# A change to a kernel

A Trainium2 kernel in Tile for eight cores. Each change is traced through the code before it is run; then its result is given, and at the end why.

## The inputs

From the reference program:

~~~python
D_MODEL = 1024
BATCH = 1
SEQ = 256
DEPTH = 2
RET_HEADS = 4
RET_QK_DIM = 128
RET_V_DIM = 256
RET_CHUNK = 128
SB_HEADS = 8
SB_HEAD_DIM = 128
SB_BLOCK = 128
D_FF = 4 * D_MODEL
ROPE_BASE = 10000.0
NORM_EPS = 1e-6
GN_EPS = 1e-5
RET_QK = RET_HEADS * RET_QK_DIM
RET_V = RET_HEADS * RET_V_DIM
SB_W = SB_HEADS * SB_HEAD_DIM
IN_SIZES = (RET_QK, RET_QK, RET_V, RET_V, SB_W, SB_W, SB_W, D_MODEL, D_MODEL)
D_IN = RET_QK * 2 + RET_V * 2 + SB_W * 3 + D_MODEL * 2
kernel_name = 'hybrid_retention_stickbreaking_gated'
_drawn_inputs = setup_float32
def setup_float32(seed: int = 0) -> dict:
    key = jax.random.key(0)
    ks = jax.random.split(key, 10)
    f32 = jnp.float32
    x = jax.random.normal(ks[0], (BATCH, SEQ, D_MODEL), f32)
    w_in = jax.random.normal(ks[1], (DEPTH, D_MODEL, D_IN), f32) * D_MODEL ** -0.5
    p_ret = jax.random.normal(ks[2], (DEPTH, RET_V, D_MODEL), f32) * RET_V ** -0.5
    p_sb = jax.random.normal(ks[3], (DEPTH, SB_W, D_MODEL), f32) * SB_W ** -0.5
    w_out = jax.random.normal(ks[4], (DEPTH, D_MODEL, D_MODEL), f32) * D_MODEL ** -0.5
    w_up = jax.random.normal(ks[5], (DEPTH, D_MODEL, D_FF), f32) * D_MODEL ** -0.5
    w_down = jax.random.normal(ks[6], (DEPTH, D_FF, D_MODEL), f32) * D_FF ** -0.5
    g_mix = 1.0 + 0.02 * jax.random.normal(ks[7], (DEPTH, D_MODEL), f32)
    g_mlp = 1.0 + 0.02 * jax.random.normal(ks[8], (DEPTH, D_MODEL), f32)
    g_final = 1.0 + 0.02 * jax.random.normal(ks[9], (D_MODEL,), f32)
    return {'x': x, 'w_in': w_in, 'p_ret': p_ret, 'p_sb': p_sb, 'w_out': w_out,
            'w_up': w_up, 'w_down': w_down, 'g_mix': g_mix, 'g_mlp': g_mlp,
            'g_final': g_final}
def setup_float32(seed=0):
    import zlib
    import numpy as np
    out = dict(_drawn_inputs(seed))
    spreads = {}
    factors = {'g_mix': 2.77, 'g_final': 8.088, 'g_mlp': 2.85}
    for name, (base, spread) in spreads.items():
        noise = np.random.default_rng([zlib.crc32(name.encode()), seed]).standard_normal(out[name].shape)
        drawn = base * np.exp(spread * noise) if base else spread * noise
        out[name] = __import__('jax').numpy.asarray(drawn.astype(out[name].dtype))
    for name, factor in factors.items():
        out[name] = (out[name] * factor).astype(out[name].dtype)
    return out
def setup_inputs():
    return {k: jnp.asarray(v).astype(jnp.bfloat16) for k, v in setup_float32(0).items()}
~~~

## The kernel

This version passes the check below. Parts that the changes do not touch are left out, as marked.

~~~python
# ... lines 1 to 3 stand in the diff
CORES = ("core_a", "core_b", "hbm")
D, S, T, NS, L = 1024, 256, 128, 2, 2
BF, F32, F32R = mybir.dt.bfloat16, mybir.dt.float32, mybir.dt.float32r
ACT = mybir.ActivationFunctionType
ALU = mybir.AluOpType
AX = mybir.AxisListType
ENG = mybir.EngineType
NEG = -1.0e30
def input_shard_spec():
    return {
        "x": (None, None, CORES),
        "p_ret": (None, None, CORES),
        "p_sb": (None, None, CORES),
        "w_out": (None, None, CORES),
        "w_up": (None, None, CORES),
# ... lines 19 to 23 left out
def const_tables():
    half = 64
    inv = 10000.0 ** (-np.arange(half, dtype=np.float64) / half)
    ang = np.arange(S, dtype=np.float64)[None, :] * inv[:, None]
    cos = np.concatenate([np.cos(ang), np.cos(ang)], 0)
    sin = np.concatenate([np.sin(ang), -np.sin(ang)], 0)
    rope = np.stack([cos, sin], 1).astype(np.float32)
    gam = 1.0 - 2.0 ** (-5.0 - np.arange(4, dtype=np.float64))
    s_i, t_i = np.arange(T)[:, None], np.arange(T)[None, :]
    dec = np.zeros((4, T, 2, T))
    for h in range(4):
        dec[h, :, 0] = gam[h] ** (T + t_i - s_i)
        dec[h, :, 1] = np.where(t_i >= s_i, gam[h] ** np.maximum(t_i - s_i, 0), 0.0)
    dec = (dec * 128.0 ** -0.5).astype(np.float32)
# ... lines 38 to 53 stand in the diff
            deps[self.writer[k]] = 1
        for k in w:
            if k in self.writer:
                deps[self.writer[k]] = 1
            for d in self.readers.get(k, ()):
                deps[d] = 1
        for k in r:
            self.readers.setdefault(k, []).append(i)
        for k in w:
# ... lines 63 to 70 stand in the diff
        succ = [[] for _ in ops]
        for i, o in enumerate(ops):
            for d in o["deps"]:
# ... lines 74 to 81 stand in the diff
        for i in range(n):
            if not left[i]:
                ready.setdefault(ops[i]["eng"], set()).add(i)
        free_at = {o["eng"]: 0.0 for o in ops}
# ... lines 86 to 91 stand in the diff
            for e, rs in ready.items():
                for i in rs:
                    t = max(free_at[e], ready_at[i])
                    a = ops[i]["alloc"]
                    if a and banks[a] <= 0:
                        later = sorted(x for x, tag in pending_free if tag == a)
# ... lines 98 to 104 stand in the diff
            (t, _), i = best
# ... lines 106 to 112 stand in the diff
                pending_free.append((end + o["lat"], tag))
# ... lines 114 to 134 stand in the diff
    GROUP = [list(range(8))]
    rope_np, dec_np, small_np = const_tables()
    rope_d = nc.inline_tensor(rope_np, name="rope_tab")
    dec_d = nc.inline_tensor(dec_np, name="decay_tab")
    small_d = nc.inline_tensor(small_np, name="small_tab")
    SYNC = mybir.DependencyInfo(mybir.DependencyClass.Sync, mybir.DependencyReason.SCHED_ONLY)
    plan = Plan()
    op = plan.op
    with tc.sbuf_pool(name="const", bufs=1) as cp, tc.sbuf_pool(name="wts", bufs=1) as wp, \
# ... lines 144 to 154 stand in the diff
        def sb(key, shape, dt=F32, bufs=2):
            V[key] = kp.tile(shape, dt, name="t_" + key[0], bufs=bufs)
# ... lines 157 to 182 stand in the diff
        W = [dict() for _ in range(L)]
        for l in range(L):
            for n in ("qs", "ks", "qr", "kr", "vs", "gr", "ga", "gb", "pr", "psb", "wo"):
                W[l][n] = wp.tile([T, 8, T], BF, name=f"w{n}{l}")
# ... lines 187 to 198 stand in the diff
                X["x", l, s] = xp.tile([T, 8, T], BF, name=f"agx{l}{s}")
                X["xs", l, s] = xp.tile([T, 8, 1], F32, name=f"agxs{l}{s}")
                X["a", l, s] = xp.tile([T, 8, 2 * T], BF, name=f"aga{l}{s}")
                X["m", l, s] = xp.tile([T, 8, T], BF, name=f"agm{l}{s}")
                X["h", l, s] = xp.tile([T, 8, T], BF, name=f"agh{l}{s}")
                X["hs", l, s] = xp.tile([T, 8, 1], F32, name=f"aghs{l}{s}")
                X["d", l, s] = xp.tile([T, 8, T], BF, name=f"a2a{l}{s}")
        for s in range(NS):
            X["f", 0, s] = xp.tile([T, 8, T + 2], BF, name=f"agf{s}")
        keys = list(X)
        with tc.collective(replica_groups=GROUP, shared_outs=[X[k][:] for k in keys], sems=len(keys)) as cc, \
                tc.manual_schedule(engines={ENG.PE, ENG.Activation, ENG.DVE, ENG.SP}):
            sem = {k: cc.sems[i] for i, k in enumerate(keys)}
# ... lines 212 to 262 stand in the diff
                        if alloc and half == 0:
# ... lines 264 to 270 stand in the diff
                   r=[("X",) + key], w=[tot])
                op("ACT", 0.19, lambda: nc.scalar.activation(sb(r, [T, 1])[:], V[tot][:], ACT.Ln, scale=1.0 / D, bias=eps[:, 0:1]), r=[tot], w=[r])
                op("ACT", 0.1, lambda: nc.scalar.activation(V[r][:], V[r][:], ACT.Exp, scale=-0.5), r=[r], w=[r])
# ... lines 274 to 280 stand in the diff
                sq, ps, st = ("sq", l, s), ("st", l, s), ("stc",) + key
                op("ACT", 0.2, lambda: nc.scalar.activation(sb(sq, [T, T], BF)[:], V[xf][:], ACT.Square), r=[xf], w=[sq])
                op("PE", 0.07, lambda: nc.tensor.matmul(psum(ps, "m", [T, 1])[:], lhsT=V[sq][:], rhs=ones_b[:], start=True, stop=True), r=[sq], w=[ps], alloc="m")
                op("DVE", 0.07, lambda: nc.vector.tensor_copy(sb(st, [T, 1])[:], V[ps][:]), r=[ps], w=[st], free=["m"])
# ... lines 285 to 291 stand in the diff
                    nc.scalar.activation(sb(("junk", s), [T, T])[:], x_tok[:, s, :], ACT.Square, accum_out=sb(st, [T, 1])[:])
                op("ACT", 0.4, sq, r=["x_tok"], w=[st])
                send(("xs", 0, s), st)
                op("ACT", act(T), lambda: nc.scalar.copy(sb(xr, [T, T], bufs=4)[:], V[ps][:]), r=[ps], w=[xr], free=["m"])
            def stage_mix(l, s):
                w, hT = W[l], X["x", l, s]
                blocks = list(range(s + 1))
                nb = s + 1
                K = lambda n, ss=s: (n, l, ss)
                tok = slice(s * T, (s + 1) * T)
                tot, rcol = norm_cols("x", ("x" + "s", l, s), l, s)
                op("DVE", 0.08, lambda: nc.vector.tensor_scalar(out=sb(K("epg"), [T, 1])[:], in0=V[tot][:], scalar1=1e-5 / D, scalar2=1e-11, op0=ALU.mult, op1=ALU.add), r=[tot], w=[K("epg")])
# ... lines 304 to 308 left out
                op("DVE", dve(T), lambda: nc.vector.tensor_copy(V[K("rb")][:, 1, :], V[rps][:]), r=[rps, K("rb")], w=[K("rb1")], free=["m"])
# ... lines 310 to 312 left out
                op("DVE", dve(2 * T, True), lambda: nc.vector.tensor_tensor(out=sb(K("r1"), [T, 2, T], BF)[:], in0=V[K("raw")][:], in1=rope[:, 0, tok].unsqueeze(1).to_broadcast([T, 2, T]), op=ALU.mult),
                   r=[K("raw"), "rope"], w=[K("r1")])
                def r2():
                    sb(K("r2"), [T, 2, T], BF)
                    for a, b in ((0, 64), (64, 0)):
                        nc.vector.tensor_tensor(out=V[K("r2")][a:a + 64], in0=V[K("raw")][b:b + 64], in1=rope[b:b + 64, 1, tok].unsqueeze(1).to_broadcast([64, 2, T]), op=ALU.mult)
                op("DVE", 2 * dve(2 * T, True), r2, r=[K("raw"), "rope"], w=[K("r2")])
                op("DVE", dve(2 * T, True), lambda: nc.vector.tensor_tensor(out=sb(K("rot"), [T, 2, T], BF, bufs=4)[:], in0=V[K("r1")][:], in1=V[K("r2")][:], op=ALU.add),
                   r=[K("r1"), K("r2")], w=[K("rot")])
                proj(K("qks"), 0, l, s, "qs", alloc="p", shape=[T, 2, T])
                proj(K("qks"), 1, l, s, "ks")
                op("DVE", dve(2 * T), lambda: nc.vector.tensor_tensor(out=sb(K("qk"), [T, 2, T], BF, bufs=4)[:], in0=V[K("qks")][:], in1=V[K("rb")][:], op=ALU.mult),
                   r=[K("qks"), K("rb"), K("rb1")], w=[K("qk")], free=["p"])
                def vmm(j, half):
                    def go():
                        if j == 0 and half == 0:
                            psum(K("vps"), "p", [T, 3 * T])
                        n, c0, c1 = ("vs", 0, T) if j == 0 else ("vr", T, 3 * T)
                        for k in range(4 * half, 4 * half + 4):
                            nc.tensor.matmul(V[K("vps")][:, c0:c1], lhsT=hT[:, k, :], rhs=w[n][:, k, :], start=(k == 0), stop=(k == 7))
# ... lines 333 to 339 stand in the diff
                    for b in blocks:
                        nc.tensor.matmul(ps[:, b, :], lhsT=V[K("rot", b)][:, 1, :], rhs=V[K("rot")][:, 0, :], start=True, stop=True)
                op("PE", nb * MM, scores, r=[K("rot", b) for b in blocks], w=[K("sc")], alloc="a")
                def scale_scores():
                    sb(K("scd"), [T, 2, T], BF)
                    for b in blocks:
                        nc.vector.scalar_tensor_tensor(out=V[K("scd")][:, b, :], in0=V[K("sc")][:, b, :], scalar=V["rcolx", l, b][:], in1=decay[:, 1 - s + b, :], op0=ALU.mult, op1=ALU.mult)
                op("DVE", nb * dve(T), scale_scores, r=[K("sc"), "decay"] + [("rcolx", l, b) for b in blocks], w=[K("scd")], free=["a"])
                def ret():
                    ps = psum(K("ret"), "a", [T, 2 * T])
                    for b in blocks:
                        nc.tensor.matmul(ps[:], lhsT=V[K("scd")][:, b, :], rhs=V[K("v", b)][:, T:3 * T], start=(b == 0), stop=(b == s))
                op("PE", nb * 2 * MM, ret, r=[K("scd")] + [K("v", b) for b in blocks], w=[K("ret")], alloc="a")
                op("DVE", 0.34, lambda: nc.vector.bn_stats(out=sb(K("bst"), [T, 6])[:], in_=V[K("ret")][:]), r=[K("ret")], w=[K("bst")])
                op("DVE", 0.07, lambda: nc.vector.bn_aggr(out=sb(K("mv"), [T, 2])[:], in_=V[K("bst")][:]), r=[K("bst")], w=[K("mv")])
                op("ACT", 0.19, lambda: nc.scalar.activation(sb(K("gn"), [T, 1])[:], V[K("mv")][:, 1:2], ACT.Ln, bias=V[K("epg")][:]), r=[K("mv"), K("epg")], w=[K("gn")])
                op("ACT", 0.1, lambda: nc.scalar.activation(V[K("gn")][:], V[K("gn")][:], ACT.Exp, scale=-0.5), r=[K("gn")], w=[K("gn")])
                op("DVE", 0.32, lambda: nc.vector.tensor_scalar(out=sb(K("nrm"), [T, T], BF)[:], in0=V[K("ret")][:, bass.ds(vhalf, T)], scalar1=V[K("mv")][:, 0:1], scalar2=V[K("gn")][:], op0=ALU.subtract, op1=ALU.mult),
                   r=[K("ret"), K("mv"), K("gn")], w=[K("nrm")], free=["a"])
                op("PE", 0.07, lambda: nc.tensor.transpose(psum(K("nt"), "m", [T, T], BF)[:], V[K("nrm")][:], ident), r=[K("nrm")], w=[K("nt")], alloc="m")
                def zmm():
                    z = psum(K("z"), "a", [T, 2, T])
# ... lines 362 to 368 stand in the diff
                op("ACT", act(nb * T), lambda: nc.scalar.activation(V[az][:, 0:nb, :], V[az][:, 0:nb, :], ACT.Ln, bias=1.0), r=[az], w=[az])
                op("DVE", dve(nb * T), lambda: nc.vector.scalar_tensor_tensor(out=sb(K("sp"), [T, 2, T], F32R)[:, 0:nb, :], in0=V[K("z")][:, 0:nb, :], scalar=0.0, in1=V[az][:, 0:nb, :], op0=ALU.max, op1=ALU.add),
                   r=[K("z"), az], w=[K("sp")])
                def cum():
                    z, sp = V[K("z")], V[K("sp")]
                    for b in blocks:
                        nc.tensor.matmul(z[:, b, :], lhsT=tri, rhs=sp[:, b, :], start=False, stop=True, skip_group_check=True)
                        if b < s:
                            nc.tensor.matmul(z[:, b, :], lhsT=neg1, rhs=sp[:, s, :], start=False, stop=True, skip_group_check=True)
                op("PE", (2 * nb - 1) * 2 * MM, cum, r=[K("sp"), "smallr"], w=[K("z")])
                op("ACT", act(nb * T), lambda: nc.scalar.activation(sb(K("wT"), [T, 2, T], BF)[:, 0:nb, :], V[K("z")][:, 0:nb, :], ACT.Exp), r=[K("z")], w=[K("wT")], free=["a"])
                def pv():
                    ps = psum(K("sbp"), "m", [T, T])
                    for b in blocks:
                        nc.tensor.matmul(ps[:], lhsT=V[K("v", b)][:, 0:T], rhs=V[K("wT")][:, b, :], start=(b == 0), stop=(b == s))
                op("PE", nb * MM, pv, r=[K("wT")] + [K("v", b) for b in blocks], w=[K("sbp")], alloc="m")
                mix = K("mix")
                op("ACT", act(T), lambda: nc.scalar.copy(sb(mix, [T, 2 * T], BF)[:, T:2 * T], V[K("sbp")][:]), r=[K("sbp")], w=[mix], free=["m"])
                for j, n in enumerate(("gr", "ga", "gb")):
                    proj(K("gps"), j, l, s, n, alloc="p" if j == 0 else None, shape=[T, 3, T])
                op("DVE", dve(3 * T), lambda: nc.vector.tensor_tensor(out=sb(K("gx"), [T, 3, T])[:], in0=V[K("gps")][:], in1=V[K("rb")][:, 1, :].unsqueeze(1).to_broadcast([T, 3, T]), op=ALU.mult),
                   r=[K("gps"), K("rb1")], w=[K("gx")], free=["p"])
                sg = K("sg")
                op("ACT", act(3 * T), lambda: nc.scalar.activation(sb(sg, [T, 3, T])[:], V[K("gx")][:], ACT.Exp, scale=-1.0), r=[K("gx")], w=[sg])
                op("ACT", act(3 * T), lambda: nc.scalar.activation(V[sg][:], V[sg][:], ACT.Ln, bias=1.0), r=[sg], w=[sg])
                op("ACT", act(3 * T), lambda: nc.scalar.activation(V[sg][:], V[sg][:], ACT.Exp, scale=-1.0), r=[sg], w=[sg])
                op("DVE", dve(T), lambda: nc.vector.tensor_tensor(out=sb(K("silu"), [T, T])[:], in0=V[K("gx")][:, 0, :], in1=V[sg][:, 0, :], op=ALU.mult), r=[K("gx"), sg], w=[K("silu")])
# ... lines 396 to 409 stand in the diff
                for j, n in enumerate(("psb", "pr")):
                    jj = 1 - j
                    for half in range(2):
                        def go(jj=jj, n=n, half=half, first=(j == half == 0)):
                            if first:
                                psum(K("bp"), "m", [T, 2, T])
                            for k in range(4 * half, 4 * half + 4):
                                nc.tensor.matmul(V[K("bp")][:, jj, :], lhsT=w[n][:, k, :], rhs=a[:, k, jj * T:(jj + 1) * T], start=(k == 0), stop=(k == 7))
                        op("PE", 4 * MM, go, r=[("w", n, l), ("X", "a", l, s)], w=[K("bp")], alloc="m" if j == half == 0 else None)
                op("DVE", dve(2 * T), lambda: nc.vector.tensor_tensor(out=sb(K("m2"), [T, 2, T])[:], in0=V[K("bp")][:], in1=V[K("sg")][:, 1:3, :], op=ALU.mult), r=[K("bp"), K("sg")], w=[K("m2")], free=["m"])
                op("DVE", dve(T), lambda: nc.vector.tensor_tensor(out=sb(K("mg"), [T, T], BF)[:], in0=V[K("m2")][:, 0, :], in1=V[K("m2")][:, 1, :], op=ALU.add), r=[K("m2")], w=[K("mg")])
                send(("m", l, s), K("mg"))
            def stage_out(l, s):
                w, m = W[l], X["m", l, s]
                K = lambda n: (n, l, s)
                xr, xn = ("xres", 2 * l, s), ("xres", 2 * l + 1, s)
                op("ACT", act(T, 1), lambda: nc.scalar.mul(sb(K("xgp"), [T, T])[:], V[xr][:], g_mlp[l]), r=[xr, "gall"], w=[K("xgp")])
                for half in range(2):
                    def go(half=half):
# ... lines 429 to 433 left out
                op("DVE", dve(T), lambda: nc.vector.scalar_tensor_tensor(out=sb(K("xg"), [T, T], BF)[:], in0=V[K("op")][:], scalar=g_mlp[l], in1=V[K("xgp")][:], op0=ALU.mult, op1=ALU.add), r=[K("op"), K("xgp")], w=[K("xg")])
                send(("h", l, s), K("xg"))
                op("DVE", dve(T), lambda: nc.vector.tensor_tensor(out=sb(xn, [T, T], bufs=4)[:], in0=V[K("op")][:], in1=V[xr][:], op=ALU.add), r=[K("op"), xr], w=[xn], free=["m"])
                stat_feature_major(xn, ("hs", l, s), l, s)
            def stage_mlp(l, s):
                w, h = W[l], X["h", l, s]
                K = lambda n: (n, l, s)
                xr = ("xres", 2 * l + 1, s)
                for g in range(2):
                    kk = ("up", l, s, g)
                    for kh in range(2):
                        for j in range(2):
                            def go(g=g, kh=kh, j=j, kk=kk):
                                if kh == j == 0:
                                    psum(kk, "p", [T, 2, T])
# ... lines 449 to 455 stand in the diff
                part = K("part")
                for hh in range(2):
                    dp = ("dp", l, s, hh)
                    if l < L - 1:
                        for g in range(2):
                            for c in range(4):
                                def go(hh=hh, c=c, g=g, dp=dp):
                                    if c == 0 and g == 0:
                                        psum(dp, "p", [T, 4, T])
# ... lines 465 to 478 stand in the diff
                        op("DVE", dve(4 * T), lambda dp=dp: nc.vector.tensor_copy(V[part][:, 4:8, :], V[dp][:]), r=[dp, part], w=[K("part2")], free=["p"])
                V_alias(K("part2"), part)
                send(("d", l, s), K("part2"), a2a=True)
                tot, rcol = norm_cols("h", ("hs", l, s), l, s)
                r2 = K("r2c")
                op("DVE", 0.07, lambda: nc.vector.tensor_tensor(out=sb(r2, [T, 1])[:], in0=V[rcol][:], in1=V[rcol][:], op=ALU.mult), r=[rcol], w=[r2])
                if l < L - 1:
                    rps = norm_rows("h", r2, l, s)
                    op("ACT", act(T), lambda: nc.scalar.copy(sb(K("rr"), [T, T])[:], V[rps][:]), r=[rps], w=[K("rr")])
# ... lines 488 to 494 stand in the diff
                d = X["d", l, s]
                sm = K("sum")
                xr, xn = ("xres", 2 * l + 1, s), ("xres", 2 * l + 2, s)
                def go():
# ... lines 499 to 505 stand in the diff
                    send(("x", l + 1, s), K("xg2"))
                    op("DVE", dve(T), lambda: nc.vector.tensor_tensor(out=sb(K("t2"), [T, T])[:], in0=V[sm][:], in1=V[K("rr")][:], op=ALU.mult), r=[sm, K("rr")], w=[K("t2")], free=["m"])
                    op("DVE", dve(T), lambda: nc.vector.tensor_tensor(out=sb(xn, [T, T], bufs=4)[:], in0=V[K("t2")][:], in1=V[xr][:], op=ALU.add), r=[K("t2"), xr], w=[xn])
                    stat_feature_major(xn, ("xs", l + 1, s), l + 10, s)
                else:
                    xf, pay, st = K("xf"), K("pay"), K("stf")
                    op("DVE", dve(T), lambda: nc.vector.scalar_tensor_tensor(out=sb(xf, [T, T])[:], in0=V[sm][:], scalar=V[K("r2c")][:], in1=V[K("xt")][:], op0=ALU.mult, op1=ALU.add), r=[sm, K("r2c"), K("xt")], w=[xf], free=["m"])
                    op("ACT", 0.4, lambda: nc.scalar.activation(sb(("junk", s), [T, T])[:], V[xf][:], ACT.Square, accum_out=sb(st, [T, 1])[:]), r=[xf], w=[st])
                    op("DVE", dve(T), lambda: nc.vector.tensor_tensor(out=sb(pay, [T, T + 2], BF)[:, 0:T], in0=V[xf][:], in1=gfin_b[:], op=ALU.mult), r=[xf, "gfin"], w=[pay])
                    def fin():
                        nc.vector.tensor_copy(V[pay][:, T:T + 1], V[st][:])
                        nc.vector.tensor_tensor(out=V[pay][:, T + 1:T + 2], in0=V[st][:], in1=V[pay][:, T:T + 1], op=ALU.subtract)
                    op("DVE", 0.3, fin, r=[st, pay], w=[pay])
                    send(("f", 0, s), pay)
            def stage_final(s):
                f = X["f", 0, s]
                tot, r, o = ("totf", s), ("rcolf", s), ("o", s)
                op("DVE", 0.1, lambda: nc.vector.tensor_reduce(out=sb(tot, [T, 1])[:], in_=f[:, :, T:T + 2], axis=AX.XY, op=ALU.add), r=[("X", "f", 0, s)], w=[tot])
                op("ACT", 0.19, lambda: nc.scalar.activation(sb(r, [T, 1])[:], V[tot][:], ACT.Ln, scale=1.0 / D, bias=eps[:, 0:1]), r=[tot], w=[r])
# ... lines 525 to 539 stand in the diff
~~~

## The check

Each version is built for the chip and then run in the instruction-level simulator with its race detector on. The run must end, and the outputs must be finite and agree with the reference within bounds. A version can fail by a data race, a semaphore race, a deadlock, NaN or inf, wrong values, a read of memory that it has not written, or a refusal by the build. The simulator fills memory that was never written with NaN and refuses most reads of bytes that still belong to an earlier tile. Tile gives a tile its slot at its first write; tiles of one tag take their slots in the order in which the code first writes them, while other ready work may be reordered; a deadlock over slots is found when the kernel is built. The race detector takes semaphore waits and drains, with what follows from them, as order. Queue order serves between TensorE's matmuls and transposes, except in the row-tile case below; on another engine it does not order a compute instruction's write after an earlier compute instruction's read, whatever the distance. It also counts as data races, when nothing orders them, two engines on one PSUM bank and 32-partition quadrant, reads included; two matmuls from different row tiles of one tiling mode into one bank and quadrant; and two Pool instructions in which different Q7 cores both read or both write the same 16 partitions, the cores being counted from each operand's start partition. A wait on an engine's compute instruction covers its earlier compute instructions. Most reads of SBUF or PSUM bytes last written under another tensor's name are refused, padding included.

## Change 1, to the kernel above

~~~diff
--- before.py
+++ after.py
@@ -1,3 +1,4 @@
+import ml_dtypes
 import numpy as np
 import concourse.bass as bass
 from concourse import mybir
@@ -38,16 +39,16 @@
     ident = np.eye(T)
     mask = np.where(s_i >= t_i, NEG, 0.0)
     tri = np.where(s_i >= t_i, -1.0, 0.0)
-    neg1 = -np.ones((T, T))
-    small = np.stack([ident, mask, tri, neg1], 1).astype(np.float32)
-    return rope, dec, small
+    small = np.stack([ident, mask, tri], 1)
+    return rope.astype(ml_dtypes.bfloat16), dec, small.astype(ml_dtypes.bfloat16)
 class Plan:
     LAT = 0.16
     def __init__(self):
         self.ops = []
         self.writer = {}
         self.readers = {}
-    def op(self, eng, dur, fn=None, r=(), w=(), alloc=None, free=(), lat=None):
+        self.at = None
+    def op(self, eng, dur, fn=None, r=(), w=(), alloc=None, free=(), lat=None, load=False):
         i = len(self.ops)
         deps = {}
         for k in r:
@@ -63,8 +64,12 @@
             self.writer[k] = i
             self.readers[k] = []
         self.ops.append(dict(eng=eng, dur=dur, fn=fn, deps=[d for d in deps if d != i], alloc=alloc,
-                             free=free, lat=self.LAT if lat is None else lat))
+                             free=free, lat=self.LAT if lat is None else lat, load=load, at=self.at))
         return i
+    def edge(self, a, b):
+        if a["eng"] == b["eng"]:
+            return LOAD_ISSUE if a["load"] and b["load"] else (0.0 if a["eng"] != "DMA" else a["lat"])
+        return a["lat"]
     def schedule(self, banks, bias):
         ops = self.ops
         n = len(ops)
@@ -74,8 +79,8 @@
                 succ[d].append(i)
         path = [0.0] * n
         for i in reversed(range(n)):
-            path[i] = ops[i]["dur"] + max([path[j] + ops[i]["lat"] for j in succ[i]], default=0.0)
-        prio = [path[i] + bias(i) for i in range(n)]
+            path[i] = ops[i]["dur"] + max([path[j] + self.edge(ops[i], ops[j]) for j in succ[i]], default=0.0)
+        prio = [path[i] + bias(ops[i]["at"]) for i in range(n)]
         left = [len(o["deps"]) for o in ops]
         ready_at = [0.0] * n
         ready = {}
@@ -86,6 +91,7 @@
         banks = dict(banks)
         pending_free = []
         order = []
+        busy = {}
         done = 0
         while done < n:
             best = None
@@ -98,7 +104,7 @@
                         if len(later) < 1 - banks[a]:
                             continue
                         t = max(t, later[-banks[a]])
-                    key = (t, -prio[i])
+                    key = (t, ready_at[i] if e == "DMA" else -prio[i])
                     if best is None or key < best[0]:
                         best = (key, i)
             assert best is not None, "no operation can run: too few PSUM banks"
@@ -106,7 +112,13 @@
             o = ops[i]
             if o["alloc"]:
                 banks[o["alloc"]] -= 1
-            end = t + o["dur"]
+            dur = o["dur"]
+            if o["eng"] == "PE":
+                tick = int(t / TICK)
+                if busy.get(tick - 1, 0.0) < 0.37 * TICK:
+                    dur *= COLD
+                busy[tick] = busy.get(tick, 0.0) + dur
+            end = t + dur
             free_at[o["eng"]] = end
             ready[o["eng"]].discard(i)
             for tag in o["free"]:
@@ -114,21 +126,24 @@
             for x in [x for x in pending_free if x[0] <= t]:
                 banks[x[1]] += 1
                 pending_free.remove(x)
-            order.append((t, len(order), i))
+            order.append((t, len(order), i, end))
             for j in succ[i]:
                 left[j] -= 1
-                same = ops[j]["eng"] == o["eng"] == "PE"
-                ready_at[j] = max(ready_at[j], end + (0.0 if same else o["lat"]))
+                ready_at[j] = max(ready_at[j], end + self.edge(o, ops[j]))
                 if not left[j]:
                     ready.setdefault(ops[j]["eng"], set()).add(j)
             done += 1
-        self.makespan = max(free_at.values())
-        return [i for _, _, i in sorted(order)]
+        self.makespan = max(x[3] for x in order)
+        self.times = sorted(order)
+        return [x[2] for x in self.times]
+TICK, COLD, LOAD_ISSUE, FLIGHT = 3.413, 1.6, 1.95, 4
 MM = 0.066
+def BIAS(at):
+    return 0.0
 def dve(n, fast=False):
     return 0.065 + n / (1920.0 if fast else 960.0)
 def act(n, ptr=0):
-    return 0.1 + n * 0.000833 + 0.093 * ptr
+    return 0.065 + n * 0.000833 + 0.093 * ptr
 def kernel(tc, ins, outs):
     nc = tc.nc
     out = outs[0]
@@ -144,11 +159,16 @@
             tc.sbuf_pool(name="xch", bufs=1) as xp, tc.sbuf_pool(name="work", bufs=2) as kp, \
             tc.psum_pool(name="ps", bufs=1) as pp:
         nc.scalar.preload_act_table_set("natural_log_exp_and_others")
-        pid = nc.sync.partition_id()
         vpid = nc.vector.partition_id()
         vhalf = nc.s_assert_within(vpid - (vpid // 2) * 2, 0, 1) * T
         BANKS = {"p": 4, "a": 2, "m": 2}
-        V = {}
+        aliases = {}
+        class Values(dict):
+            def __missing__(self, k):
+                return self[aliases[k]]
+        V = Values()
+        def V_alias(new, old):
+            aliases[new] = old
         def psum(key, tag, shape, dt=F32):
             V[key] = pp.tile(shape, dt, tag=tag, name="ps_" + key[0], bufs=BANKS[tag])
             return V[key]
@@ -157,26 +177,27 @@
             return V[key]
         x_tok = cp.tile([T, NS, T], BF, name="x_tok")
         nc.sync.dma_start(out=x_tok[:], in_=ins["x"][0].rearrange("(t p) n -> p t n", p=T))
+        small = cp.tile([T, 3, T], BF, name="small")
+        nc.sync.dma_start(out=small[:], in_=small_d[:, :, :])
         gtmp = cp.tile([T, 4], BF, name="gtmp")
         nc.sync.dma_start(out=gtmp[:, 0:2], in_=ins["g_mix"].rearrange("l p -> p l"))
         nc.sync.dma_start(out=gtmp[:, 2:4], in_=ins["g_mlp"].rearrange("l p -> p l"))
-        small = cp.tile([T, 4, T], F32, name="small")
-        nc.scalar.dma_start(out=small[:], in_=small_d[:, :, :])
-        eps = cp.tile([T, 2], F32, name="eps")
-        nc.vector.memset(eps[:, 0:1], 1e-6)
+        eps = cp.tile([T, 1], F32, name="eps")
+        nc.vector.memset(eps[:], 1e-6)
         ones_f = cp.tile([T, T], F32, name="ones_f")
         nc.vector.memset(ones_f[:], 1.0)
+        neg_f = cp.tile([T, T], F32, name="neg_f")
+        nc.vector.memset(neg_f[:], -1.0)
         ones_b = cp.tile([T, 1], BF, name="ones_b")
         nc.vector.memset(ones_b[:], 1.0)
-        smallb = cp.tile([T, 2, T], BF, name="smallb")
+        ident_t = cp.tile([T, T], F32, name="ident_f")
+        ident_f = ident_t[:]
         smallr = cp.tile([T, 2, T], F32R, name="smallr")
         gall = cp.tile([T, 4], F32, name="gall")
-        ident_f = small[:, 0, :]
-        ident, mask = (smallb[:, i, :] for i in range(2))
+        ident, mask = (small[:, i, :] for i in range(2))
         tri, neg1 = (smallr[:, i, :] for i in range(2))
         g_mix = [gall[:, l:l + 1] for l in range(L)]
         g_mlp = [gall[:, 2 + l:3 + l] for l in range(L)]
-        rope_f = cp.tile([T, 2, S], F32, name="rope_f")
         rope = cp.tile([T, 2, S], BF, name="rope")
         decay = cp.tile([T, 2, T], F32, name="decay")
         gfin_b = cp.tile([T, T], BF, name="gfin_b")
@@ -187,12 +208,15 @@
             W[l]["vr"] = wp.tile([T, 8, 2 * T], BF, name=f"wvr{l}")
             W[l]["up"] = wp.tile([T, 8, 512], BF, name=f"wup{l}")
             W[l]["dn"] = wp.tile([T, 4, D], BF, name=f"wdn{l}")
-        head = pid // 2
-        offs = {
-            "qs": 3072 + pid * 128, "ks": 4096 + pid * 128, "vs": 5120 + pid * 128,
-            "qr": head * 128, "kr": 512 + head * 128, "vr": 1024 + head * 256,
-            "gr": 2048 + pid * 128, "ga": 6144 + pid * 128, "gb": 7168 + pid * 128,
-        }
+        offs = {}
+        def read_index():
+            pid = nc.sync.partition_id()
+            head = pid // 2
+            offs.update({
+                "qs": 3072 + pid * 128, "ks": 4096 + pid * 128, "vs": 5120 + pid * 128,
+                "qr": head * 128, "kr": 512 + head * 128, "vr": 1024 + head * 256,
+                "gr": 2048 + pid * 128, "ga": 6144 + pid * 128, "gb": 7168 + pid * 128, "head": head,
+            })
         X = {}
         for l in range(L):
             for s in range(NS):
@@ -212,51 +236,68 @@
             SEND_US = {"x": 0.73, "xs": 0.02, "a": 1.46, "m": 0.73, "h": 0.73, "hs": 0.02, "d": 0.73, "f": 0.75}
             def send(key, src_key, a2a=False):
                 def go():
-                    dst = X[key]
-                    pat = dict(rearrange="R p S f -> S p R f") if a2a else dict(repeat="R p f -> S p R f")
-                    inc = cc.remote_dma_broadcast_einops(dst[:], V[src_key][:], remote_sem=sem[key], **pat)
+                    dst, src = X[key], V[src_key]
+                    if a2a:
+                        inc = cc.remote_dma_broadcast_einops(dst[:], src[:], remote_sem=sem[key], rearrange="R p S f -> S p R f")
+                    elif key[0] in "am":
+                        inc = cc.remote_dma_broadcast_einops(
+                            dst[:].rearrange("(r a) k f -> r a k f", r=8), src[:].rearrange("(a k) f -> a k f", k=8), remote_sem=sem[key], repeat="R a k f -> S R a k f")
+                    else:
+                        inc = cc.remote_dma_broadcast_einops(dst[:], src[:], remote_sem=sem[key], repeat="R p f -> S p R f")
                     cc.wait_inc(sem[key], inc, acquire=[dst[:]])
                 op("POOL", 0.06, go, r=[src_key], w=[("trig",) + key], lat=0.38)
                 op("DMA", SEND_US[key[0]], None, r=[("trig",) + key], w=[("X",) + key], lat=0.2)
             queue = []
             def load(key, us, dst, src):
+                i = load.n
+                load.n += 1
                 def go():
-                    ld = nc.sync.dma_start(out=dst, in_=src)
-                    if len(queue) >= 2:
-                        tc.add_manual_dep(ld.ins, queue[-2].ins.name, SYNC, reason="two loads in flight")
+                    if not offs and i >= 2:
+                        read_index()
+                    ld = nc.sync.dma_start(out=dst(), in_=src())
+                    if i >= FLIGHT:
+                        tc.add_manual_dep(ld.ins, queue[i - FLIGHT].ins.name, SYNC, reason="loads in flight")
                     queue.append(ld)
-                op("DMA", us, go, r=[], w=[key, "load order"], lat=0.2)
+                op("DMA", us, go, r=[("ld", i - FLIGHT)] if i >= FLIGHT else ["head loads"], w=[key, ("ld", i)], lat=0.9, load=True)
+            load.n = 0
             def load_in(l, n):
                 wd = 256 if n == "vr" else 128
-                src = ins["w_in"][l].rearrange("(k p) n -> p k n", p=T)[:, :, bass.ds(offs[n], wd)]
-                load(("w", n, l), 1.46 if wd == 128 else 1.56, W[l][n][:], src)
-            def load_rest(l):
-                for n, a in (("pr", "p_ret"), ("psb", "p_sb"), ("wo", "w_out")):
-                    load(("w", n, l), 1.46, W[l][n][:], ins[a][l].rearrange("(k p) n -> p k n", p=T))
-                src = ins["w_up"][l].rearrange("(k p) n -> p k n", p=T)
                 for h in range(2):
-                    load(("w", "up", l, h), 1.58, W[l]["up"][:, 4 * h:4 * h + 4, :], src[:, 4 * h:4 * h + 4, :])
-                src = ins["w_down"][l].rearrange("(k p) n -> p k n", p=T)
-                for h in range(2):
-                    load(("w", "dn", l, h), 1.58, W[l]["dn"][:, 2 * h:2 * h + 2, :], src[:, 2 * h:2 * h + 2, :])
-            op("DMA", 2.2, None, w=["x_tok", "gtmp", "small"], lat=0.2)
-            for n in ("qr", "kr", "qs", "ks"):
+                    load(("w", n, l, h), 0.73 if wd == 128 else 0.78, lambda h=h: W[l][n][:, 4 * h:4 * h + 4, :],
+                         lambda h=h: ins["w_in"][l].rearrange("(k p) n -> p k n", p=T)[:, 4 * h:4 * h + 4, bass.ds(offs[n], wd)])
+            def load_sq(l, n):
+                a = {"pr": "p_ret", "psb": "p_sb", "wo": "w_out"}[n]
+                load(("w", n, l), 0.73, lambda: W[l][n][:], lambda: ins[a][l].rearrange("(p k) n -> p k n", p=T))
+            def load_mlp(l):
+                for n, a, step in (("up", "w_up", 2), ("dn", "w_down", 1)):
+                    for h in range(4):
+                        load(("w", n, l, h), 0.78, lambda n=n, h=h, step=step: W[l][n][:, step * h:step * (h + 1), :],
+                             lambda a=a, h=h, step=step: ins[a][l].rearrange("(k p) n -> p k n", p=T)[:, step * h:step * (h + 1), :])
+            op("DMA", 0.9, None, w=["x_tok", "gtmp", "small", "head loads"], lat=0.9)
+            load_sq(0, "psb")
+            load_sq(0, "pr")
+            for n in ("qs", "ks"):
                 load_in(0, n)
-            load("rope_f", 0.76, rope_f[:], rope_d[:, :, :])
-            load("decay", 0.37, decay[:], dec_d[bass.ds(head, 1), :, :, :].rearrange("o s b t -> (o s) b t"))
-            for n in ("vr", "vs", "gr", "ga", "gb"):
+            load("rope", 0.37, lambda: rope[:], lambda: rope_d[:, :, :])
+            for n in ("qr", "kr"):
                 load_in(0, n)
-            load_rest(0)
-            for n in ("qr", "kr", "qs", "ks", "vr", "vs", "gr", "ga", "gb"):
+            load("decay", 0.37, lambda: decay[:], lambda: dec_d[bass.ds(offs["head"], 1), :, :, :].rearrange("o s b t -> (o s) b t"))
+            for n in ("vs", "vr", "gr", "ga", "gb"):
+                load_in(0, n)
+            load_sq(0, "wo")
+            load_mlp(0)
+            for n in ("qs", "ks", "qr", "kr", "vs", "vr", "gr", "ga", "gb"):
                 load_in(1, n)
-            load("gfin", 0.2, gfin_b[:], ins["g_final"][:].partition_broadcast(T))
-            load_rest(1)
-            op("DVE", 0.3, lambda: nc.vector.tensor_copy(smallb[:], small[:, 0:2, :]), r=["small"], w=["smallb"])
+            for n in ("psb", "pr", "wo"):
+                load_sq(1, n)
+            load_mlp(1)
+            load("gfin", 0.2, lambda: gfin_b[:], lambda: ins["g_final"][:].partition_broadcast(T))
             op("DVE", 0.07, lambda: nc.vector.tensor_copy(gall[:], gtmp[:]), r=["gtmp"], w=["gall"])
-            op("DVE", 0.3, lambda: nc.vector.tensor_copy(smallr[:], small[:, 2:4, :]), r=["small"], w=["smallr"])
-            op("DVE", 0.6, lambda: nc.vector.tensor_copy(rope[:], rope_f[:]), r=["rope_f"], w=["rope"])
-            def mms(key, outs_, n_groups, step, wkeys, rkeys, first_alloc=None, extra_r=()):
-                pass
+            op("DVE", 0.2, lambda: nc.vector.tensor_copy(ident_f, ident), r=["small"], w=["ident_f"])
+            def round_tables():
+                nc.vector.tensor_copy(tri, small[:, 2, :])
+                nc.vector.tensor_copy(neg1, neg_f[:])
+            op("DVE", 0.3, round_tables, r=["small"], w=["smallr"])
             def proj(key, j, l, s, n, alloc=None, shape=None):
                 for half in range(2):
                     def go(half=half):
@@ -264,7 +305,7 @@
                             psum(key, alloc, shape)
                         for k in range(4 * half, 4 * half + 4):
                             nc.tensor.matmul(V[key][:, j, :], lhsT=W[l][n][:, k, :], rhs=X["x", l, s][:, k, :], start=(k == 0), stop=(k == 7))
-                    op("PE", 4 * MM, go, r=[("w", n, l), ("X", "x", l, s)], w=[key], alloc=alloc if half == 0 else None)
+                    op("PE", 4 * MM, go, r=[("w", n, l, half), ("X", "x", l, s)], w=[key], alloc=alloc if half == 0 else None)
             def norm_cols(tag, key, l, s):
                 tot, r = ("tot" + tag, l, s), ("rcol" + tag, l, s)
                 op("DVE", 0.08, lambda: nc.vector.tensor_reduce(out=sb(tot, [T, 1])[:], in_=X[key][:].rearrange("p r o -> p (r o)"), axis=AX.X, op=ALU.add),
@@ -274,7 +315,7 @@
                 return tot, r
             def norm_rows(tag, r, l, s):
                 dg, ps = ("diag" + tag, l, s), ("rb" + tag, l, s)
-                op("DVE", 0.2, lambda: nc.vector.tensor_scalar(out=sb(dg, [T, T])[:], in0=ident_f, scalar1=V[r][:], scalar2=None, op0=ALU.mult), r=[r, "small"], w=[dg])
+                op("DVE", 0.2, lambda: nc.vector.tensor_scalar(out=sb(dg, [T, T])[:], in0=ident_f, scalar1=V[r][:], scalar2=None, op0=ALU.mult), r=[r, "ident_f"], w=[dg])
                 op("PE", 0.22, lambda: nc.tensor.matmul(psum(ps, "m", [T, T])[:], lhsT=ones_f[:], rhs=V[dg][:], start=True, stop=True), r=[dg], w=[ps], alloc="m")
                 return ps
             def stat_feature_major(xf, key, l, s):
@@ -285,7 +326,7 @@
                 send(key, st)
             def stage_input(s):
                 ps, xg, st, xr = ("xin", s), ("xg", -1, s), ("stc", -1, s), ("xres", 0, s)
-                op("PE", 0.1, lambda: nc.tensor.transpose(psum(ps, "m", [T, T], BF)[:], x_tok[:, s, :], ident), r=["x_tok", "smallb"], w=[ps], alloc="m")
+                op("PE", 0.1, lambda: nc.tensor.transpose(psum(ps, "m", [T, T], BF)[:], x_tok[:, s, :], ident), r=["x_tok", "small"], w=[ps], alloc="m")
                 op("DVE", dve(T), lambda: nc.vector.tensor_scalar(out=sb(xg, [T, T], BF)[:], in0=V[ps][:], scalar1=g_mix[0], scalar2=None, op0=ALU.mult), r=[ps, "gall"], w=[xg])
                 send(("x", 0, s), xg)
                 def sq():
@@ -333,7 +374,7 @@
                     return go
                 for j, n in ((0, "vs"), (1, "vr")):
                     for half in range(2):
-                        op("PE", 4 * MM * (1 + j), vmm(j, half), r=[("w", n, l), ("X", "x", l, s)], w=[K("vps")], alloc="p" if j == half == 0 else None)
+                        op("PE", 4 * MM * (1 + j), vmm(j, half), r=[("w", n, l, half), ("X", "x", l, s)], w=[K("vps")], alloc="p" if j == half == 0 else None)
                 op("ACT", act(3 * T, 1), lambda: nc.scalar.activation(sb(K("v"), [T, 3 * T], BF, bufs=4)[:], V[K("vps")][:], ACT.Copy, scale=V[rcol][:]), r=[K("vps"), rcol], w=[K("v")], free=["p"])
                 def scores():
                     ps = psum(K("sc"), "a", [T, 2, T])
@@ -362,7 +403,7 @@
                     for b in blocks:
                         nc.tensor.matmul(z[:, b, :], lhsT=V[K("qk", b)][:, 1, :], rhs=V[K("qk")][:, 0, :], start=(b == 0), stop=False, skip_group_check=True)
                     nc.tensor.matmul(z[:, s, :], lhsT=ident, rhs=mask, start=False, stop=True, skip_group_check=True)
-                op("PE", (nb + 1) * MM, zmm, r=[K("qk", b) for b in blocks] + ["smallb"], w=[K("z")], alloc="a")
+                op("PE", (nb + 1) * MM, zmm, r=[K("qk", b) for b in blocks] + ["small"], w=[K("z")], alloc="a")
                 az = K("az")
                 op("ACT", act(nb * T), lambda: nc.scalar.activation(sb(az, [T, 2, T])[:, 0:nb, :], V[K("z")][:, 0:nb, :], ACT.Abs), r=[K("z")], w=[az])
                 op("ACT", act(nb * T), lambda: nc.scalar.activation(V[az][:, 0:nb, :], V[az][:, 0:nb, :], ACT.Exp, scale=-1.0), r=[az], w=[az])
@@ -396,14 +437,6 @@
                 op("DVE", dve(T), lambda: nc.vector.tensor_tensor(out=V[mix][:, 0:T], in0=V[K("nt")][:], in1=V[K("silu")][:], op=ALU.mult), r=[K("nt"), K("silu"), mix], w=[K("mix2")], free=["m"])
                 V_alias(K("mix2"), mix)
                 send(("a", l, s), K("mix2"))
-            def V_alias(new, old):
-                aliases[new] = old
-            aliases = {}
-            _get = V.__class__.__getitem__
-            class Values(dict):
-                def __missing__(self, k):
-                    return self[aliases[k]]
-            V = Values()
             def stage_branch(l, s):
                 w, a = W[l], X["a", l, s]
                 K = lambda n: (n, l, s)
@@ -449,7 +482,7 @@
                                 for k in range(4 * kh, 4 * kh + 4):
                                     c = 2 * g + j
                                     nc.tensor.matmul(V[kk][:, j, :], lhsT=w["up"][:, k, c * T:(c + 1) * T], rhs=h[:, k, :], start=(k == 0 and j == 0), stop=(k == 7), skip_group_check=True)
-                            op("PE", 4 * MM, go, r=[("w", "up", l, kh), ("X", "h", l, s)], w=[kk], alloc="p" if kh == j == 0 else None)
+                            op("PE", 4 * MM, go, r=[("w", "up", l, 2 * kh), ("w", "up", l, 2 * kh + 1), ("X", "h", l, s)], w=[kk], alloc="p" if kh == j == 0 else None)
                     rl, u = ("rl", l, s, g), ("u", l, s, g)
                     op("ACT", act(2 * T), lambda rl=rl, kk=kk: nc.scalar.activation(sb(rl, [T, 2, T], BF, bufs=4)[:], V[kk][:], ACT.Relu), r=[kk], w=[rl], free=["p"])
                     op("DVE", dve(2 * T, True), lambda rl=rl, u=u: nc.vector.tensor_tensor(out=sb(u, [T, 2, T], BF, bufs=4)[:], in0=V[rl][:], in1=V[rl][:], op=ALU.mult), r=[rl], w=[u])
@@ -465,14 +498,14 @@
                                     for j in range(2 * g, 2 * g + 2):
                                         cols = slice((hh * 4 + c) * T, (hh * 4 + c + 1) * T)
                                         nc.tensor.matmul(V[dp][:, c, :], lhsT=w["dn"][:, j, cols], rhs=V["u", l, s, g][:, j - 2 * g, :], start=(j == 0 and c == 0), stop=(j == 3), skip_group_check=True)
-                                op("PE", 2 * MM, go, r=[("w", "dn", l, g), ("u", l, s, g)], w=[dp], alloc="p" if c == 0 and g == 0 else None)
+                                op("PE", 2 * MM, go, r=[("w", "dn", l, 2 * g), ("w", "dn", l, 2 * g + 1), ("u", l, s, g)], w=[dp], alloc="p" if c == 0 and g == 0 else None)
                     else:
                         for j in range(4):
                             def go(hh=hh, j=j, dp=dp):
                                 if j == 0:
                                     psum(dp, "p", [T, 4, T])
                                 nc.tensor.matmul(V[dp][:].rearrange("p c t -> p (c t)"), lhsT=V["u", l, s, j // 2][:, j % 2, :], rhs=w["dn"][:, j, hh * 512:(hh + 1) * 512], start=(j == 0), stop=(j == 3))
-                            op("PE", 4 * MM, go, r=[("w", "dn", l, j // 2), ("u", l, s, j // 2)], w=[dp], alloc="p" if j == 0 else None)
+                            op("PE", 4 * MM, go, r=[("w", "dn", l, j), ("u", l, s, j // 2)], w=[dp], alloc="p" if j == 0 else None)
                     if hh == 0:
                         op("ACT", act(4 * T), lambda dp=dp: nc.scalar.copy(sb(part, [T, 8, T], BF)[:, 0:4, :], V[dp][:]), r=[dp], w=[part], free=["p"])
                     else:
@@ -488,7 +521,7 @@
                     op("ACT", act(T, 1), lambda: nc.scalar.mul(sb(K("rg"), [T, T])[:], V[rps][:], g_mix[l + 1]), r=[rps], w=[K("rg")], free=["m"])
                     op("ACT", act(T, 1), lambda: nc.scalar.mul(sb(K("xgp2"), [T, T])[:], V[xr][:], g_mix[l + 1]), r=[xr], w=[K("xgp2")])
                 else:
-                    op("PE", 0.07, lambda: nc.tensor.transpose(psum(K("xtp"), "m", [T, T])[:], V[xr][:], ident_f), r=[xr], w=[K("xtp")], alloc="m")
+                    op("PE", 0.07, lambda: nc.tensor.transpose(psum(K("xtp"), "m", [T, T])[:], V[xr][:], ident_f), r=[xr, "ident_f"], w=[K("xtp")], alloc="m")
                     op("ACT", act(T), lambda: nc.scalar.copy(sb(K("xt"), [T, T])[:], V[K("xtp")][:]), r=[K("xtp")], w=[K("xt")], free=["m"])
             def stage_sum(l, s):
                 K = lambda n: (n, l, s)
@@ -499,7 +532,7 @@
                     psum(sm, "m", [T, T])
                     for r in range(8):
                         nc.tensor.matmul(V[sm][:], lhsT=ident, rhs=d[:, r, :], start=(r == 0), stop=(r == 7))
-                op("PE", 8 * MM, go, r=[("X", "d", l, s), "smallb"], w=[sm], alloc="m")
+                op("PE", 8 * MM, go, r=[("X", "d", l, s), "small"], w=[sm], alloc="m")
                 if l < L - 1:
                     op("DVE", dve(T), lambda: nc.vector.tensor_tensor(out=sb(K("t1"), [T, T])[:], in0=V[sm][:], in1=V[K("rg")][:], op=ALU.mult), r=[sm, K("rg")], w=[K("t1")])
                     op("DVE", dve(T), lambda: nc.vector.tensor_tensor(out=sb(K("xg2"), [T, T], BF)[:], in0=V[K("t1")][:], in1=V[K("xgp2")][:], op=ALU.add), r=[K("t1"), K("xgp2")], w=[K("xg2")])
@@ -525,15 +558,17 @@
                 op("ACT", 0.1, lambda: nc.scalar.activation(V[r][:], V[r][:], ACT.Exp, scale=-0.5), r=[r], w=[r])
                 op("DVE", 0.6, lambda: nc.vector.tensor_scalar(out=sb(o, [T, 8, T], BF)[:], in0=f[:, :, 0:T], scalar1=V[r][:], scalar2=None, op0=ALU.mult), r=[r], w=[o])
                 op("DMA", 2.8, lambda: nc.sync.dma_start(out=out[0, s * T:(s + 1) * T, :].rearrange("t (r f) -> t r f", r=8), in_=V[o][:]), r=[o], w=[("out", s)])
+            def record(fn, l, s, *args):
+                plan.at = (l, fn.__name__[6:], s)
+                fn(*args)
             for s in range(NS):
-                stage_input(s)
+                record(stage_input, 0, s, s)
             for l in range(L):
                 for st in (stage_mix, stage_branch, stage_out, stage_mlp, stage_sum):
                     for s in range(NS):
-                        st(l, s)
+                        record(st, l, s, l, s)
             for s in range(NS):
-                stage_final(s)
-            for i in plan.schedule(BANKS, lambda i: 0.0):
+                record(stage_final, L, s, s)
+            for i in plan.schedule(BANKS, BIAS):
                 if plan.ops[i]["fn"]:
                     plan.ops[i]["fn"]()
-            print("planned", plan.makespan)
~~~

### Trace

1. The hunks, in order.
 - `const_tables`: `ml_dtypes` is imported. `rope` and `small` become bf16 tables, and `small` loses its fourth plane.
 - `Plan`: `op` gains `load`/`at`. `edge` supplies latencies, DMA ties go by `ready_at`, and PE time is inflated when cold.
 - Constants: `TICK, COLD, LOAD_ISSUE, FLIGHT`, `BIAS`, and a new `act` estimate.
 - `Values`/`V_alias` move to the top. `small` is `[T,3,T]` BF on SP; `eps` is `[T,1]`; `neg_f` and `ident_t` are new; `smallb` and `rope_f` go.
 - `offs` is filled lazily by `read_index`.
 - `send` uses a new layout for "a" and "m". Loads are split, four are in flight, and square weights use `(p k)`.
 - Consumers take new keys: `("w", n, l, half)`, "small", "ident_f", and quarters of `up`/`dn`.
 - The recording loop goes through `record`.

2. Tables. Identity, mask and triangle hold 0, 1, -1 and -1e30. Zero and plus or minus one are exact in bf16, and `mask` was already cast to bf16 through `smallb`. `rope` was rounded to bf16 on VectorE and is now rounded on the host. Both loads go bf16 to bf16, so SP makes no DMA cast, which the Trainium skill's DMA page would reserve for GpSimd. Closed.

3. New constant tiles: who writes them before the first read? `ident_f` is written by `nc.vector.tensor_copy(ident_f, ident)` under key "ident_f". `norm_rows` and the `xtp` transpose list that key. `tri` and `neg1` are written in `round_tables`, from `small[:, 2, :]` and `neg_f[:]`. `neg_f` is memset to -1.0 before the plan. Both outputs are F32R written by a copy, as before, and `cum` lists "smallr". `eps[:, 1:2]` was never memset in the passing version, and the printed readers use `eps[:, 0:1]`. The `nt` transpose uses `ident` without a key, but the DMA into `small` is issued before the plan and Tile adds the semaphore. Closed.

4. Aliases. `V = Values()` now precedes `psum` and `sb`, which store into that same object. `send` of `K("mix2")` reaches `__missing__`, then `self[aliases[k]]`, which is the `mix` tile. `K("part2")` does likewise. `V_alias` is bound before any stage runs. Closed.

5. Load order. Can `queue[i - FLIGHT]` miss or name the wrong load? The head op ends at 0.9, and its non-load DMA edge adds 0.9, so loads 0 to 3 are ready at 1.8. Their op numbers 1 to 4 tie, and a strict `<` keeps the first one iterated; a small set of 1 to 4 iterates in ascending order.
 Load 0 runs 1.8 to 2.53, load 1 to 3.26, load 2 to 3.99, load 3 to 4.72. Load 4 is ready at 2.53 + 1.95 = 4.48 and load 5 at 5.21. Each `ready_at` is `end` of load i-4 plus 1.95, so it rises with i. The key `(t, ready_at)` therefore picks the smaller i in the middle and at the end too. At load 4 the queue holds four entries and index 0 is load 0. Sends between them append nothing to `queue`. Closed.

6. `offs`. Loads 0 and 1 are `psb` and `pr`, which do not use it. Load 2 is the first half of `qs`; `not offs and i >= 2` calls `read_index` before `dst()` and `src()` run. `decay` is load 11 and reads `offs["head"]`, set by the same call. The lambdas bind `h`, `n`, `a`, `step` as defaults, or close over per-call `l`, `n`, `wd`. Closed.

7. Split keys against bytes read. `proj` with half 0 reads k 0 to 3, and load h=0 writes `4*h:4*h+4` = 0:4; half 1 is 4:8. `vmm` matches. `up` has step 2: kh=0 reads k 0 to 3, and quarters 0 and 1 write 0:2 and 2:4; kh=1 uses quarters 2 and 3. `dn` has step 1: g=1 reads j 2 and 3, keys 2 and 3; the last layer reads key j. `psb` and `pr` keep `("w", n, l)`. The key used for `wo` lies in omitted lines 429 to 433; the load still writes `("w", "wo", l)`. Closed as far as printed.

8. The new exchange layout. The source view `(a k) f -> a k f`, k=8, maps partition q to a = q//8, k = q%8. The destination `(r a) k f -> r a k f`, r=8, gives a = 16 rows per rank. Rank 3, q = 21 gives a=2, k=5, landing at partition 3*16+2 = 50, slot 5. Global feature 3*128+21 = 405 = 50*8+5. The weights `(p k) n -> p k n` put row p*8+k at partition p, slot k, so row 405 is at 50, 5. First case: rank 0, q=0 gives 0,0. Last: rank 7, q=127 gives partition 127, slot 7, row 1023. Both sides contract the same features. Columns `jj*T` are unaltered: retention in 0:T, stick-breaking in T:2T. The same holds for "m" with `wo`.

9. Are these layouts also confined to the right tensors? `key[0] in "am"` is true for "a" and "m" only; "x", "xs", "h", "hs", "f" miss, and "d" takes `a2a`. `up` and `w_in` keep `(k p)` and their inputs "h" and "x" keep `p R f`. All eight ranks fill 8*16 = 128 partitions, so no destination byte stays unwritten, and each key keeps its own semaphore with `inc` taken from the same call. Closed.

10. Legality of the source view: dimension k steps one whole partition in a non-leading position. The Trainium skill's DMA page warns that an SBUF-side pattern like this builds but mis-addresses for DGE copies. It also says that a destination walked through a shape register is exempt. How `remote_dma_broadcast_einops` lowers the view is not printed. Here a and k together walk 128 consecutive partitions, so the pair can be expressed as one leading step, or as separate descriptors. The destination has partition leading and k inside the row, which is the legal form. The suspicion stays open as a risk; no printed line turns it into a failure.

11. Slots under the new order. PSUM tags keep 4 + 2 + 2 banks with the same `alloc`/`free` pairs, and `t` still waits for `pending_free`. Same-engine edges of 0.0 still sort a successor after its predecessor, because every duration is positive. For the SBUF tags with two slots, `rcolx` is the tight one: `(1,0)` takes the slot of `(0,0)`, last read by `scale_scores` of `(0,1)`. Layer 1's norm follows the whole of layer 0's chain for s=0, through the exchanges, while that read needs only layer 0's mix. `v`, `rot` and `qk` have four slots for four instances. No cycle appears.

12. Space and loop. Per partition, `rope_f` (2048 bytes) and `smallb` (512) go and `small` shrinks from 2048 to 768; `neg_f` and `ident_t` add 1024. Use falls. `record` calls `stage_input(s)`, `st(l, s)` and `stage_final(s)` with matching arguments, and `BIAS(None)` is harmless.

13. Weighing. No fault is certain. The riskiest access is the partition-splitting source in `send`, whose numbering is closed by `rearrange("(p k) n -> p k n", p=T)` in `load_sq`. If that view is mis-addressed, wrong values would follow; if it is unsupported, a refusal. A slot deadlock from the new order comes after those. The forecast is a pass.

Verdict before the run: it passes the check (chance of passing: 71 in 100).

### Result

The version was refused by the build.

~~~text
AssertionError: an SBUF operand that walks partition rows in a dim other than its first is built with AP.rearrange_multi_partition, not passed as a plain AP: AP(tensor=Tile(name='aga01_189', shape=VecI64([128, 8, 256]), dtype=dt.bfloat16, base_partition=0, manual_sbuf_range=None, manual_base_name=None, donated_from=None), offset=0, ap=[[32768, 8], [2048, 16], [256, 8], [1, 256]], const_val=None, runtime_checks=(), dep_tracking_offset=None)
~~~

## Trying a fix

The message refuses an SBUF operand on tile `aga01_189`, shape [128, 8, 256]: `X["a", 0, 1]`, the destination that `send` passes. One partition row holds 8 * 256 = 2048 elements. `dst[:].rearrange("(r a) k f -> r a k f", r=8)` gives [32768, 8], [2048, 16], [256, 8], [1, 256]: the second dim steps one row, the first sixteen. Step 10 of the trace took this side as legal and suspected only the source. The source view `"(a k) f -> a k f"` has the same form, its k stepping one row after a steps eight, so it is due for the same refusal. Change 1 set both off in the branch `key[0] in "am"`. A repair can declare both walks through the named builder; the numbering must stay, because `load_sq` relies on it.

~~~diff
--- before.py
+++ after.py
@@ -242,5 +242,5 @@
                     elif key[0] in "am":
                         inc = cc.remote_dma_broadcast_einops(
-                            dst[:].rearrange("(r a) k f -> r a k f", r=8), src[:].rearrange("(a k) f -> a k f", k=8), remote_sem=sem[key], repeat="R a k f -> S R a k f")
+                            dst[:].rearrange_multi_partition("(r a) k f -> r a k f", r=8), src[:].rearrange_multi_partition("(a k) f -> a k f", k=8), remote_sem=sem[key], repeat="R a k f -> S R a k f")
                     else:
                         inc = cc.remote_dma_broadcast_einops(dst[:], src[:], remote_sem=sem[key], repeat="R p f -> S p R f")
~~~

Both operands that walk rows outside their first dim now come from the builder the message names, with the same patterns and sizes, so feature 405 still lands at partition 50, slot 5. The builder's signature is not printed; taking the arguments of `rearrange` is an assumption. The refusal came before any simulation, so a slot deadlock from the new order, or a race, may have been hidden. No tile or count changes. A pass is more likely than not. Chance of passing: 77 in 100.

The patched version passed the check.

The run confirms that the build accepts both views through `rearrange_multi_partition`, with the arguments that the forecast assumed, and that no hidden second fault follows in the check; the patched version was not run on a chip. Both views were changed together, so the source's half is not proven by itself. The patch cures the fault: the pattern, the row numbering and the order stay, and nothing of the change is given up.

## Why change 1 failed

The deciding rule is the message's own: an SBUF operand that walks partition rows in a dim other than its first may not be passed as a plain AP. Before the change these lines were protected because `send` passed `dst[:]` and `V[src_key][:]` whole, with partitions in the first dim alone. The Trainium skill's DMA page supports the concern: an SBUF-side DMA pattern that steps whole partitions in a later dim is mis-addressed, except for a destination walked through a shape register.

On a chip. The build refuses this version, so no program exists and nothing reaches a chip.

The trace in hindsight. Step 10 went wrong. It said "The destination has partition leading and k inside the row, which is the legal form", but the operand passed is a view in which r and a both walk partitions. Its steps could be written out before the run from the printed tile `[T, 8, 2 * T]`.

For the source the step did see that "dimension k steps one whole partition in a non-leading position" and cited the warning. It then left this as an open risk, with the thought that the pair "can be expressed as one leading step", without asking whether a plain AP may be passed in that form. Step 13 again placed the risk in the source, though it did list a refusal as possible. The feature numbering in step 8 recounts correctly, and the patched version keeps it.

To carry over. When a change splits the partition axis of an SBUF operand of a DMA or remote send, write out the [step, count] list of every operand, destination included, and check that no dim after the first steps whole partition rows in a plain AP.
